# A change to a kernel

A Trainium2 kernel in raw Bass for eight cores. Each change is traced through the code before it is run; then its result is given, and at the end why.

## The inputs

From the reference program:

~~~python
D_MODEL = 1024
BATCH = 8
SEQ = 8192
DEPTH = 1
HEAD_DIM = 64
N_Q_HEADS = 8
N_KV_HEADS = 2
GQA_GROUP = N_Q_HEADS // N_KV_HEADS
D_ATTN = N_Q_HEADS * HEAD_DIM
D_KV = N_KV_HEADS * HEAD_DIM
D_CONV = D_MODEL - D_ATTN
D_MIX = D_ATTN + D_CONV
D_IN = D_ATTN + 2 * D_KV + 3 * D_CONV
WINDOW = 128
BLOCK = 128
CONV_WIDTH = 3
D_FF = 2816
ROPE_THETA = 10000.0
EPS = 1e-6
N_MOD = 6
def setup_inputs(seed: int = 0) -> dict:
    key = jax.random.key(seed)
    ks = jax.random.split(key, 20)
    f32 = jnp.float32
    nrm = lambda k, shape, scale: (jax.random.normal(k, shape, f32) * scale)
    gain = lambda k, shape: 1.0 + 0.05 * jax.random.normal(k, shape, f32)
    L = DEPTH
    return {
        "x": jax.random.normal(ks[0], (BATCH, SEQ, D_MODEL), f32),
        "c": jax.random.normal(ks[1], (BATCH, D_MODEL), f32),
        "positions": jnp.arange(SEQ, dtype=jnp.int32)[None, :]
                     + jax.random.randint(ks[2], (BATCH, 1), 0, 4096, dtype=jnp.int32),
        "ada_w": nrm(ks[3], (L, D_MODEL, N_MOD * D_MODEL), 0.5 * D_MODEL ** -0.5),
        "ada_b": nrm(ks[4], (L, N_MOD * D_MODEL), 0.02),
        "norm1_g": gain(ks[5], (L, D_MODEL)),
        "w_in": nrm(ks[6], (L, D_MODEL, D_IN), D_MODEL ** -0.5),
        "b_in": nrm(ks[7], (L, D_IN), 0.02),
        "conv_w": nrm(ks[8], (L, CONV_WIDTH, D_CONV), CONV_WIDTH ** -0.5),
        "attn_sinks": nrm(ks[9], (L, N_Q_HEADS), 0.5),
        "out_norm_attn_g": gain(ks[10], (L, D_ATTN)),
        "out_norm_conv_g": gain(ks[11], (L, D_CONV)),
        "w_o": nrm(ks[12], (L, D_MIX, D_MODEL), D_MIX ** -0.5),
        "norm2_g": gain(ks[13], (L, D_MODEL)),
        "w_up": nrm(ks[14], (L, D_MODEL, 2 * D_FF), D_MODEL ** -0.5),
        "ffn_conv_w": nrm(ks[15], (L, CONV_WIDTH, D_FF), CONV_WIDTH ** -0.5),
        "ffn_conv_b": nrm(ks[16], (L, D_FF), 0.02),
        "w_down": nrm(ks[17], (L, D_FF, D_MODEL), D_FF ** -0.5),
        "final_norm_g": gain(ks[18], (D_MODEL,)),
    }
~~~

## The kernel

This version passes the check below. Parts that the changes do not touch are left out, as marked.

~~~python
import math
from contextlib import ExitStack
import numpy as np
import concourse.bass as bass
import concourse.mybir as mybir
from concourse.bass_utils import run_bass_kernel_spmd
F32 = mybir.dt.float32
BF16 = mybir.dt.bfloat16
I32 = mybir.dt.int32
AF = mybir.ActivationFunctionType
ALU = mybir.AluOpType
D = 1024
DFF = 2816
NJ = DFF // 128
T = 512
EPS = 1e-6
C1 = 6.28125
C2 = 2 * math.pi - 6.28125
NWI = 2
NWU = 4
NA1 = 3
NWD = 8
DNB = 4
NSG = 4
A_KIND = ["q", "q", "q", "q", "k"] + ["xs", "gb", "gc"] * 4
DELTA = 0.10
MSPAN = 0.84
def staged(n, names, cost):
    for t in range(n + len(names) - 1):
        for s in range(len(names) - 1, -1, -1):
            if 0 <= t - s < n:
                yield names[s], t - s
        yield None, cost
def weight_units():
    yield from (("ada", v, kc) for v in (0, 1) for kc in range(8))
    yield from (("win", p, h) for p in range(9) for h in range(2))
    yield from (("ada", 2, kc) for kc in range(8))
    yield from (("wo", kc, 0) for kc in range(8))
    yield from (("ada", v, kc) for v in (3, 4, 5) for kc in range(8))
    yield from (("wup", j, h) for j in range(4) for h in range(2))
    for t in range(NJ):
        if 0 < t < NJ - 3:
            yield from (("wup", t + 3, h) for h in range(2))
        yield "wdn", t, 0
UNITS = list(weight_units())
def pieces(kind, i):
    for u, (k, p, _) in enumerate(UNITS):
        if k == kind and p == i:
            yield "st", u
# ... lines 50 to 118 left out
        yield None, 1.2
    yield from staged(4, ["tr2", "ev2"], 2.2)
def ffn_order(c):
    for t in range(NJ + 2):
        if t < NJ:
            yield "gate", t
        if t in (1, 2):
            yield "ldx", t - 1
        if 1 <= t < NJ + 1:
            yield "val", t - 1
            yield "conv", t - 1
        if 2 <= t < NJ + 2:
            yield "silu", t - 2
            yield "mul", t - 2
        if c == 0 and 0 < t < NJ - 3:
            yield from pieces("wup", t + 3)
        if c == 0 and t < NJ:
            yield from pieces("wdn", t)
        yield None, 3.6 if 0 < t < NJ else 1.8 if t <= NJ else 0.5
    for ph in range(2):
        for j in range(0, NJ, DNB):
            yield "dn", ph * NJ + j
            yield None, 1.1 * min(DNB, NJ - j)
        for tt in range(4):
            yield "dn_ev", ph * 4 + tt
            if tt % 2 == 1:
                yield None, 1.0
    yield "sq3", 0
    yield None, 1.0
    yield "rstd3", 0
    yield None, 1.0
    for hf in range(2):
        yield "fin", hf
        yield None, 1.0
def schedule(NCH):
    out = [(n, 0, i) for n, i in mixer_order(0) if n is not None]
    ffn = [(n, c, i) for c in range(NCH) for n, i in ffn_order(c)]
    mix = [(n, c, i) for c in range(1, NCH) for n, i in mixer_order(c)]
    TF = sum(i for n, i in ffn_order(0) if n is None)
    TM = sum(i for n, i in mixer_order(1) if n is None)
    tf = tm = 0.0
    fi = mi = 0
    started = 0
    while fi < len(ffn) or mi < len(mix):
        if mi < len(mix) and (fi >= len(ffn) or tm <= tf):
            n, c, i = mix[mi]
            if c != started:
                started = c
                tm = max(tm, c - 1 + DELTA)
                continue
            mi += 1
            if n is None:
                tm += i / TM * MSPAN
            else:
                out.append((n, c, i))
        else:
            n, c, i = ffn[fi]
            fi += 1
            if n is None:
                tf += i / TF
            else:
                out.append((n, c, i))
    return out
def score_tiles(c, qb):
    kbs = (["prev"] if c * 4 + qb > 0 else []) + ["cur"]
    return [(g, kb) for g in range(2) for kb in kbs]
# ... lines 185 to 187 left out
    def use(key, bank):
        uses[key] = (bank, count[bank])
        count[bank] += 1
# ... lines 191 to 211 left out
        elif n in ("atr", "wo"):
# ... lines 213 to 223 left out
def build_nc(S):
    NCH = S // T
# ... lines 226 to 228 left out
    def din(name, shape, dt=F32):
        return nc.dram_tensor(name, shape, dt, kind="ExternalInput").ap()
    x_d = din("x", [S, D])
# ... lines 232 to 254 left out
    out_d = nc.dram_tensor("out", [S, D], F32, kind="ExternalOutput").ap()
    ws_bf = nc.dram_tensor("ws_bf", [9 + NJ, 128, 8 * 256], BF16, kind="Internal").ap()
    wdn_bf = nc.dram_tensor("wdn_bf", [DFF, D], BF16, kind="Internal").ap()
    with ExitStack() as stack:
        def sb(name, shape, dt=F32):
            return stack.enter_context(nc.sbuf_tensor("sb_" + name, shape, dt))
        def sem(name):
            return stack.enter_context(nc.semaphore(name))
        ps = [stack.enter_context(nc.psum_tensor(f"ps{i}", [128, 512], F32)) for i in range(8)]
        psb = [p[:].bitcast(BF16) for p in ps]
        xin = [sb(f"xin{i}", [128, 4, D]) for i in range(2)]
        hTm = sb("hTm", [128, 8, T], BF16)
        hTf = sb("hTf", [128, 8, T], BF16)
        wsi = [sb(f"wsi{i}", [128, 8, 256], BF16) for i in range(NWI)]
        wsu = [sb(f"wsu{i}", [128, 8, 256], BF16) for i in range(NWU)]
        wdn_all = sb("wdn", [128, NWD, 512], BF16)
        wdn = [wdn_all[:, i, :] for i in range(NWD)]
        stg = [sb(f"stg{i}", [128, D]) for i in range(NSG)]
        wd_ob = [sb(f"wd_ob{i}", [128, D], BF16) for i in range(2)]
        Wo_sb = sb("Wo_sb", [128, 8, D], BF16)
        qkraw = sb("qkraw", [128, 5, T], BF16)
        qr = sb("qr", [128, 4, T], BF16)
        kz = [[sb(f"kz{s}{g}", [128, T], BF16) for g in range(2)] for s in range(2)]
        posi = sb("posi", [128, T], I32)
# ... lines 279 to 286 left out
        xn = [pT_all[:, 2 * i:2 * i + 2, :].rearrange("p a t -> p (a t)") for i in range(4)]
# ... lines 288 to 296 left out
        a1b = [sb(f"a1b{i}", [128, T]) for i in range(NA1)]
# ... lines 298 to 301 left out
        stt_ = sb("stt_", [128, 24])
        rs_v = sb("rs_v", [128, 24])
        rs_y = sb("rs_y", [128, 24])
        expo = sb("expo", [128, 8])
        rc_i = sb("rc_i", [128, 4])
        den = sb("den", [128, 8])
        rec = sb("rec", [128, 8])
        junk_m = cbuf[1][:].bitcast(BF16)
        junk_f = a1b[1][:].bitcast(BF16)
        ccol = sb("ccol", [128, 8])
        ca = sb("ca", [128, 8])
        ca_bf = sb("ca_bf", [128, 8], BF16)
        ca_rep = wdn_all[:, 0:2, :].rearrange("p a t -> p (a t)").rearrange("p (k m) -> p k m", k=8)
        adabc = sb("adabc", [128, 32])
        modc = sb("modc", [128, 32])
# ... lines 317 to 327 left out
        gcat = sb("gcat", [128, 8])
# ... lines 329 to 332 left out
        g_b = [hTf[:].rearrange("p k t -> p (k t)").bitcast(F32)[:, 0:D], gfin_b[:]]
# ... lines 334 to 344 left out
        d_small = sem("d_small")
        d_stg = [sem(f"d_stage{i}") for i in range(NSG)]
        d_swi = [sem(f"d_win_out{i}") for i in range(NWI)]
        d_swu = [sem(f"d_wup_out{i}") for i in range(NWU)]
        d_wdo = [sem(f"d_wdown_out{i}") for i in range(2)]
        d_gfin = sem("d_gfin")
        d_x = [[sem(f"d_x{i}{h}") for h in range(2)] for i in range(2)]
        d_xf = [[sem(f"d_xfirst{i}{h}") for h in range(2)] for i in range(2)]
        d_out = [[sem(f"d_out{i}{h}") for h in range(2)] for i in range(2)]
        d_pos = sem("d_pos")
        d_wi = [sem(f"d_wsi{i}") for i in range(NWI)]
        d_wu = [sem(f"d_wsu{i}") for i in range(NWU)]
        d_wd = [sem(f"d_wdn{i}") for i in range(NWD)]
        s_ca = sem("act_ca")
        s_const = sem("dve_const")
        s_ada = sem("pe_ada_shift")
        s_castv = sem("dve_cast")
        s_castp = sem("pool_cast")
        s_mod = sem("dve_mod")
        s_rr = sem("dve_rr")
        s_trig = sem("act_trig")
        s_sq = sem("act_sq")
        s_sqa = sem("act_sq_attn")
        s_sq3 = sem("act_sq_final")
        s_xn = [sem("pool_xn1"), sem("dve_xn2")]
        s_rt = sem("pool_rope")
        s_kz0 = sem("pool_kz0")
        s_uin = sem("pool_conv_in")
        s_uout = sem("pool_conv_out")
        s_c0 = sem("act_conv0")
        s_ysq = sem("act_ysq")
# ... lines 376 to 383 left out
        s_rstd = [sem(f"pool_rstd{w}") for w in range(3)]
# ... lines 385 to 389 left out
        def freed(key):
            b, n = uses[key]
            return ps_free[b], n + 1
        def filled(key):
            b, n = uses[key]
            return ps_full[b], n + 1
        def on_pool(u):
            return UNITS[u][0] in ("ada", "win", "wup")
        def cast(u):
            return (s_castp if on_pool(u) else s_castv), sum(on_pool(x) == on_pool(u) for x in range(u + 1))
        unit_no = {x: u for u, x in enumerate(UNITS)}
        def target(u):
            kind, p, h = UNITS[u]
            if kind == "ada":
                return adasb[p][:, h, :]
            if kind == "wo":
                return Wo_sb[:, p, :]
            if kind == "wdn":
                return wd_ob[p % 2][:]
            buf = wsi[p % NWI] if kind == "win" else wsu[p % NWU]
            return buf[:, 4 * h:4 * h + 4, :].rearrange("p k n -> p (k n)")
        def source(u):
            kind, p, h = UNITS[u]
            if kind == "ada":
                return adaw_d[h * 128:(h + 1) * 128, p * D:(p + 1) * D]
            if kind == "wo":
                return wo_d[p * 128:(p + 1) * 128, :]
            if kind == "wdn":
                return wdn_d[p * 128:(p + 1) * 128, :]
            return (winl_d if kind == "win" else wupl_d)[p, :, h * D:(h + 1) * D]
        def wait_target(e, u):
            kind, p, _ = UNITS[u]
            e.wait_ge(d_stg[u % NSG], 16 * (u // NSG + 1))
            if kind == "ada" and p in (3, 5):
                e.wait_ge(s_ada, 1 if p == 3 else 2)
            elif kind == "ada" and p == 4:
                e.wait_ge(*filled(("g", 0, 1)))
            elif kind == "wo":
                e.wait_ge(*filled(("modc", 0, 0)))
            elif kind == "win" and p >= NWI:
                e.wait_ge(*filled(("win", 0, 2 * (p - NWI) + 1)))
                e.wait_ge(d_swi[p % NWI], 16 * (p // NWI))
            elif kind == "wup" and p >= NWU:
                e.wait_ge(*filled(("val", 0, p - NWU)))
                e.wait_ge(d_swu[p % NWU], 16 * (p // NWU))
            elif kind == "wdn" and p >= 2:
                e.wait_ge(d_wdo[p % 2], 16 * (p // 2))
        def loads(k, first, n):
            return sum(x % n == k % n for x in range(first, k + 1))
        block = stack.enter_context(nc.Block())
        @block.tensor
        def _(e):
            def start_use(key):
                b, n = uses[key]
                if n > 0:
                    e.wait_ge(ps_free[b], n)
                return ps[b], psb[b], ps_full[b]
            e.wait_ge(s_const, 2)
            for n, c, i in order:
# ... lines 449 to 560 left out
                elif n in ("gate", "val"):
# ... lines 562 to 567 left out
                    if n == "gate" and i == 0:
                        for tt in range(4):
                            e.wait_ge(*freed(("tr2", c, tt)))
                    off = 0 if n == "gate" else 128
                    p, _, full = start_use((n, c, i))
# ... lines 573 to 576 left out
                elif n == "dn":
                    ph, j0 = divmod(i, NJ)
                    j1 = min(j0 + DNB, NJ)
                    for tt in range(4):
                        if j0 == 0:
                            start_use(("dn", c, ph * 4 + tt))
                        for j in range(j0, j1):
                            k = (c * 2 + ph) * NJ + j
                            if tt == 0:
                                e.wait_ge(d_wd[k % NWD], 16 * (k // NWD + 1))
                                if ph == 0:
                                    e.wait_ge(*freed(("val", c, j)))
                            ins = e.matmul(ps[tt][:, :], lhsT=fT[:, j, tt * 128:(tt + 1) * 128], rhs=wdn[k % NWD],
                                           start=j == 0, stop=j == NJ - 1)
# ... lines 591 to 595 left out
        def _(e):
            na = 0
            e.wait_ge(d_small, 17 * 16)
            e.activation(out=ca[:], in_=ccol[:], func=AF.Silu).then_inc(s_ca, 1)
            e.activation(out=esink[:], in_=sinks_b[:], func=AF.Exp).then_inc(s_ca, 1)
            for n, c, i in order:
                slot = c % 2
                if n == "trig":
                    e.wait_ge(s_rr, c + 1)
                    if c == 0:
                        e.wait_ge(s_const, 2)
                    e.activation(out=sinT[:], in_=rr[:], func=AF.Sin)
                    na += 1
                    e.activation(out=absr[:], in_=rr[:], func=AF.Abs).then_inc(a_seq, 1)
                    e.wait_ge(a_seq, na)
                    e.activation(out=cosT[:], in_=absr[:], func=AF.Sin, bias=halfpi[:, 0:1], scale=-1.0).then_inc(s_trig, 1)
                elif n == "sq1":
                    e.wait_ge(s_trig, c + 1)
                    for tt in range(4):
                        if tt % 2 == 0:
                            if c < 2:
                                e.wait_ge(d_xf[c][tt // 2], 16)
                            else:
                                e.wait_ge(d_x[slot][tt // 2], 16 * (c // 2))
                        if 8 * c + tt > 0:
                            e.wait_ge(s_sq, 8 * c + tt)
                        e.activation(out=junk_m, in_=xin[slot][:, tt, :], func=AF.Square, scale=1.0 / 32,
                                     accum_out=stt_[:, tt:tt + 1]).then_inc(s_sq, 1)
                elif n == "sq2":
                    for tt in range(4):
# ... lines 626 to 628 left out
                            e.wait_ge(s_sqa, 4 * (c + 1))
                        else:
                            e.wait_ge(s_sq, 8 * c + 4 + tt)
                        e.activation(out=junk_m, in_=xin[slot][:, tt, :], func=AF.Square, scale=1.0 / 32,
                                     accum_out=stt_[:, 4 + tt:5 + tt]).then_inc(s_sq, 1)
                elif n == "sq3":
                    for tt in range(4):
                        e.wait_ge(*freed(("dn", c, tt)))
                        e.wait_ge(*freed(("dn", c, 4 + tt)))
                        if tt == 0:
                            e.wait_ge(*freed(("val", c, NJ - 1)))
                        else:
                            e.wait_ge(s_sq3, 4 * c + tt)
                        e.activation(out=junk_f, in_=xin[slot][:, tt, :], func=AF.Square, scale=1.0 / 32,
                                     accum_out=stt_[:, 8 + tt:9 + tt]).then_inc(s_sq3, 1)
                elif n in ("ev1", "ev2"):
                    hT, ac, sh = (hTm, a1c, sh1) if n == "ev1" else (hTf, a2c, sh2)
                    if c == 0 and i == 0:
                        e.wait_ge(s_mod, 1 if n == "ev1" else 2)
                    key = ("tr1" if n == "ev1" else "tr2", c, i)
                    b, _ = uses[key]
                    e.wait_ge(*filled(key))
                    for kc in (2 * i, 2 * i + 1):
                        ins = e.activation(out=hT[:, kc, :], in_=psb[b][:, (kc % 2) * T:(kc % 2 + 1) * T],
                                           func=AF.Identity, bias=sh[:, kc:kc + 1], scale=ac[:, kc:kc + 1])
                    ins.then_inc(ps_free[b], 1)
                elif n == "win_ev" and i < 17:
# ... lines 656 to 659 left out
                    if kind in ("q", "k"):
                        e.wait_ge(*filled(key))
                        e.activation(out=qkraw[:, i, :], in_=ps[b][:, :], func=AF.Identity,
                                     bias=bcol[:, i:i + 1]).then_inc(ps_free[b], 1)
                    elif kind == "xs":
                        e.wait_ge(*filled(key))
                        if cc >= 2:
                            e.wait_ge(*freed(("win", c, i - 5)))
                        e.activation(out=xs_sb[cc % 2][:], in_=ps[b][:, :], func=AF.Identity,
                                     bias=bcol[:, i:i + 1]).then_inc(ps_free[b], 1)
                    elif kind == "gb":
                        e.wait_ge(*freed(key))
                        e.activation(out=cbuf[cc % 2][:], in_=ub[cc % 2][:, 2:T + 2], func=AF.Copy,
                                     scale=cw[:, cc * 3 + 2:cc * 3 + 3]).then_inc(s_c0, 1)
                    else:
                        e.wait_ge(*freed(key))
                        e.activation(out=ysq[cc][:], in_=yT[:, 4 + cc, :], func=AF.Square).then_inc(s_ysq, 1)
                elif n == "sc":
                    for k in range(len(score_tiles(c, i))):
                        key = ("sc", c, i * 4 + k)
                        b, _ = uses[key]
                        e.wait_ge(*filled(key))
                        e.activation(out=pT[(i * 4 + k) % 8], in_=ps[b][:, :], func=AF.Exp,
                                     scale=0.125).then_inc(ps_free[b], 1)
                elif n == "anorm":
                    e.wait_ge(*freed(("pv", c, 2 * i + 1)))
# ... lines 686 to 688 left out
                    e.activation(out=junk_m[:, 0:512], in_=yat[:], func=AF.Square, scale=512 ** -0.5,
                                 accum_out=stt_[:, 12 + i:13 + i]).then_inc(s_sqa, 1)
                elif n == "aev":
                    key = ("atr", c, i)
                    b, _ = uses[key]
                    e.wait_ge(*filled(key))
                    e.activation(out=yT[:, 0:4, i * 128:(i + 1) * 128],
                                 in_=psb[b][:, 0:512].rearrange("p (k t) -> p k t", k=4),
                                 func=AF.Copy).then_inc(ps_free[b], 1)
                elif n == "conv":
                    k = c * NJ + i
                    b, _ = uses[("gate", c, i)]
                    e.wait_ge(*filled(("gate", c, i)))
                    if k >= NA1:
                        e.wait_ge(*freed(("val", *divmod(k - NA1, NJ))))
                    if c > 0 and i < NA1 and k % NA1 == 1:
                        e.wait_ge(s_sq3, 4 * c)
                    e.activation(out=a1b[k % NA1][:], in_=ps[b][:, :], func=AF.Identity, bias=fcb[:, i:i + 1],
                                 scale=fcw[:, i * 3 + 2:i * 3 + 3])
                    if c > 0 and i == 0:
                        e.wait_ge(s_fixc, 2 * c)
                    e.activation(out=gcar[:, i, :], in_=ps[b][:, T - 2:T], func=AF.Copy).then_inc(s_car, 1)
                elif n == "silu":
                    k = c * NJ + i
                    e.wait_ge(*freed(("gate", c, i)))
                    if c > 0:
                        e.wait_ge(s_fix, k - NJ + 1)
                    e.activation(out=a1b[k % NA1][:], in_=a1b[k % NA1][:], func=AF.Silu).then_inc(s_silu, 1)
        @block.vector
        def _(e):
# ... lines 719 to 732 left out
                for g in range(2):
                    e.memset(kz[s][g][:], 0.0)
            e.wait_ge(s_ca, 2)
            e.tensor_copy(out=ca_bf[:], in_=ca[:]).then_inc(s_const, 1)
            e.tensor_copy(out=ca_rep, in_=ca[:, :].unsqueeze(2).broadcast_to([128, 8, 128])).then_inc(s_const, 1)
            for n, c, i in order:
                slot = sK = c % 2
                if n == "st" and not on_pool(i):
                    kind, p, _ = UNITS[i]
                    wait_target(e, i)
                    if kind == "wo":
                        if p == 0:
                            e.wait_ge(*freed(("g", 0, 1)))
                        e.scalar_tensor_tensor(out=target(i), in0=stg[i % NSG][:], scalar=gcat[:, p:p + 1], in1=g_b[0],
                                               op0=ALU.mult, op1=ALU.mult).then_inc(s_castv, 1)
                    elif kind == "wdn":
                        if p == 0:
                            e.wait_ge(*freed(("g", 1, 1)))
                        e.tensor_tensor(out=target(i), in0=stg[i % NSG][:], in1=g_b[1], op=ALU.mult).then_inc(s_castv, 1)
                elif n == "gev":
                    e.wait_ge(*filled(("g", i, 0)))
                    e.wait_ge(*filled(("g", i, 1)))
                    for h in range(2):
                        b, _ = uses[("g", i, h)]
                        e.tensor_tensor(out=g_b[i][:, h * 512:(h + 1) * 512], in0=ps[b][:, :],
                                        in1=g_b[i][:, h * 512:(h + 1) * 512], op=ALU.add).then_inc(ps_free[b], 1)
                elif n == "mod":
                    k = 16 * i
                    ac, ng = ((a1c, n1g), (a2c, n2g))[i]
                    e.wait_ge(*filled(("modc", 0, i)))
                    e.tensor_tensor(out=modc[:, k:k + 16], in0=ps[0][:, 0:16], in1=adabc[:, k:k + 16],
                                    op=ALU.add).then_inc(ps_free[0], 1)
                    e.wait_ge(*freed(("modc", 0, i)))
                    e.scalar_tensor_tensor(out=ac[:], in0=modc[:, k + 8:k + 16], scalar=1.0, in1=ng[:],
                                           op0=ALU.add, op1=ALU.mult).then_inc(s_mod, 1)
                elif n == "rope_a":
                    e.wait_ge(d_pos, 16 * (c + 1))
# ... lines 770 to 773 left out
                    e.wait_ge(v_seq, nv + 1)
                    e.tensor_scalar(out=ang[:], in0=kf[:], scalar1=invf[:, 0:1], scalar2=None, op0=ALU.mult).then_inc(v_seq, 1)
                    e.wait_ge(v_seq, nv + 2)
                    e.tensor_scalar(out=cosT[:], in0=ang[:], scalar1=1.0 / (2 * math.pi), scalar2=None,
                                    op0=ALU.mult).then_inc(v_seq, 1)
                    e.wait_ge(v_seq, nv + 3)
                    e.tensor_copy(out=posi[:], in_=cosT[:]).then_inc(v_seq, 1)
# ... lines 781 to 783 left out
                elif n == "rope_b":
                    e.wait_ge(v_seq, nv)
                    e.scalar_tensor_tensor(out=rr[:], in0=kf[:], scalar=-C1, in1=ang[:], op0=ALU.mult, op1=ALU.add).then_inc(v_seq, 1)
                    e.wait_ge(v_seq, nv + 1)
                    e.scalar_tensor_tensor(out=rr[:], in0=kf[:], scalar=-C2, in1=rr[:], op0=ALU.mult, op1=ALU.add).then_inc(v_seq, 1)
                    e.wait_ge(v_seq, nv + 2)
                    nv += 2
                    e.tensor_scalar(out=rr[:], in0=rr[:], scalar1=3.1415925, scalar2=-3.1415925, op0=ALU.min,
                                    op1=ALU.max).then_inc(s_rr, 1)
                elif n == "xn2":
                    if i == 0:
                        e.wait_ge(s_rstd[1], c + 1)
                    e.tensor_scalar(out=xn[i], in0=xin[slot][:, i, :], scalar1=rs_y[:, 4 + i:5 + i],
                                    scalar2=None, op0=ALU.mult).then_inc(s_xn[1], 1)
                elif n == "win_ev" and i >= 17:
                    key = ("win", c, i)
                    b, _ = uses[key]
                    e.wait_ge(*filled(key))
                    e.tensor_tensor(out=Vaug[sK][:, i - 17, :, 0:64], in0=ps[b][:, 0:128].rearrange("p (g d) -> p g d", g=2),
                                    in1=bv_b[:].rearrange("p (g d) -> p g d", g=2), op=ALU.add).then_inc(ps_free[b], 1)
                elif n == "win_ev" and A_KIND[i] == "gb":
# ... lines 805 to 808 left out
                    bc = bcol[:, i:i + 1]
                    e.wait_ge(*filled(key))
                    e.wait_ge(*freed(("win", c, i - 1)))
                    if 4 * c + cc >= 2:
# ... lines 813 to 815 left out
                    e.scalar_tensor_tensor(out=ub[s2][:, 2:T + 2], in0=ps[b][:, :], scalar=bc, in1=xs_sb[s2][:],
                                           op0=ALU.add, op1=ALU.mult).then_inc(ps_free[b], 1)
                    e.wait_ge(s_uin, 4 * c + cc + 1)
                    e.wait_ge(s_c0, 4 * c + cc + 1)
                    e.scalar_tensor_tensor(out=cbuf[s2][:], in0=ub[s2][:, 1:T + 1], scalar=cw[:, cc * 3 + 1:cc * 3 + 2],
                                           in1=cbuf[s2][:], op0=ALU.mult, op1=ALU.add).then_inc(v_seq, 1)
                    e.wait_ge(v_seq, nv + 1)
                    e.scalar_tensor_tensor(out=cbuf[s2][:], in0=ub[s2][:, 0:T], scalar=cw[:, cc * 3:cc * 3 + 1],
                                           in1=cbuf[s2][:], op0=ALU.mult, op1=ALU.add).then_inc(v_seq, 1)
                    nv += 2
                elif n == "win_ev" and A_KIND[i] == "gc":
# ... lines 827 to 829 left out
                    e.wait_ge(v_seq, nv)
                    e.wait_ge(*filled(key))
                    e.scalar_tensor_tensor(out=yT[:, 4 + cc, :], in0=ps[b][:, :], scalar=bcol[:, i:i + 1],
                                           in1=cbuf[cc % 2][:], op0=ALU.add, op1=ALU.mult).then_inc(ps_free[b], 1)
                elif n == "rope_ev":
                    key = ("rope_mm", c, i)
# ... lines 836 to 887 left out
                elif n == "conv":
# ... lines 889 to 896 left out
                    e.scalar_tensor_tensor(out=a1[:, 2:T], in0=ps[b][:, 0:T - 2], scalar=fcw[:, i * 3:i * 3 + 1],
                                           in1=a1[:, 2:T], op0=ALU.mult, op1=ALU.add).then_inc(ps_free[b], 1)
                elif n == "mul":
                    k = c * NJ + i
                    b, _ = uses[("val", c, i)]
                    e.wait_ge(s_silu, k + 1)
                    e.wait_ge(*filled(("val", c, i)))
                    e.tensor_tensor(out=fT[:, i, :], in0=a1b[k % NA1][:], in1=ps[b][:, :], op=ALU.mult).then_inc(ps_free[b], 1)
                elif n == "dn_ev":
                    ph, tt = divmod(i, 4)
                    e.wait_ge(*filled(("dn", c, i)))
                    xc = xin[slot][:, tt, ph * 512:(ph + 1) * 512]
                    e.tensor_tensor(out=xc, in0=xc, in1=ps[tt][:, :], op=ALU.add).then_inc(ps_free[tt], 1)
                elif n == "fin":
                    e.wait_ge(s_rstd[2], c + 1)
                    if c == 0 and i == 0:
                        e.wait_ge(d_gfin, 16)
                    for tt in (i * 2, i * 2 + 1):
                        e.scalar_tensor_tensor(out=xin[slot][:, tt, :], in0=xin[slot][:, tt, :], scalar=rs_y[:, 8 + tt:9 + tt],
                                               in1=gfin_b[:], op0=ALU.mult, op1=ALU.mult).then_inc(s_fin, 1)
        @block.gpsimd
        def _(e):
            np_ = 0
            def add_eps(cols, src, np_):
                e.tensor_scalar(out=rs_v[:, cols], in0=src, scalar1=EPS, scalar2=None, op0=ALU.add).then_inc(p_seq, 1)
                e.wait_ge(p_seq, np_ + 1)
                return np_ + 1
            def load_pos(c):
                e.dma_start(out=posi[:], in_=pos_d[0:1, c * T:(c + 1) * T].partition_broadcast(128)).then_inc(d_pos, 16)
            load_pos(0)
            e.wait_ge(s_const, 2)
            for n, c, i in order:
                if n == "st":
                    kind, p, h = UNITS[i]
                    if on_pool(i):
                        wait_target(e, i)
                        e.tensor_copy(out=target(i), in_=stg[i % NSG][:]).then_inc(s_castp, 1)
                    if kind == "wdn":
                        e.wait_ge(*cast(i))
                        e.dma_start(out=wdn_bf[p * 128:(p + 1) * 128, :], in_=wd_ob[p % 2][:]).then_inc(d_wdo[p % 2], 16)
                    elif h == 1 and kind in ("win", "wup"):
                        e.wait_ge(*cast(i))
                        if kind == "win":
# ... lines 940 to 953 left out
                elif n == "silu" and i == NJ - 1 and c + 1 < NCH:
# ... lines 955 to 958 left out
                    e.tensor_tensor(out=gfix[:, :, 1:2], in0=gcar[:, :, 1:2], in1=w0, op=ALU.mult)
                    e.tensor_tensor(out=gfix[:, :, 0:1], in0=gcar[:, :, 0:1], in1=w0, op=ALU.mult)
                    e.tensor_tensor(out=gtmp[:], in0=gcar[:, :, 1:2], in1=w1, op=ALU.mult).then_inc(s_fixc, 1)
                    e.wait_ge(s_fixc, 2 * c + 1)
                    e.tensor_tensor(out=gfix[:, :, 0:1], in0=gfix[:, :, 0:1], in1=gtmp[:], op=ALU.add).then_inc(s_fixc, 1)
                    e.wait_ge(s_fixc, 2 * c + 2)
                elif n == "xn1":
                    if i == 0:
                        e.wait_ge(s_rstd[0], c + 1)
                        if c > 0:
                            e.wait_ge(*filled(("tr2", c - 1, 3)))
                    e.tensor_scalar(out=xn[i], in0=xin[c % 2][:, i, :], scalar1=rs_y[:, i:i + 1],
                                    scalar2=None, op0=ALU.mult).then_inc(s_xn[0], 1)
                elif n == "win_ev" and i < 17 and A_KIND[i] == "gb":
                    cc = (i - 5) // 3
                    s2 = cc % 2
                    if cc >= 2:
                        e.wait_ge(*freed(("win", c, i - 5)))
                    elif c > 0:
# ... lines 978 to 986 left out
                elif n == "rope_ev":
# ... lines 988 to 992 left out
                    if i >= 2:
                        e.wait_ge(s_qk, 5 * c + i - 1)
                    e.tensor_tensor(out=ta[:], in0=qkraw[:, i, :], in1=cosT[:], op=ALU.mult).then_inc(s_rt, 1)
                    e.wait_ge(s_rt, 5 * c + i + 1)
                    e.wait_ge(*freed(("rope_mm", c, i)))
# ... lines 998 to 1006 left out
                elif n in ("rstd1", "rstd2", "rstd3"):
                    w = int(n[-1]) - 1
                    if w < 2:
                        e.wait_ge(s_sq, 8 * c + 4 * w + 4)
                        if c > 0:
                            e.wait_ge(s_xn[w], 4 * c)
                    else:
                        e.wait_ge(s_sq3, 4 * (c + 1))
                        if c > 0:
                            e.wait_ge(s_fin, 4 * c)
                    np_ = add_eps(slice(4 * w, 4 * w + 4), stt_[:, 4 * w:4 * w + 4], np_)
                    e.tensor_tensor(out=rs_y[:, 4 * w:4 * w + 4], in0=rs_v[:, 4 * w:4 * w + 4], in1=expo[:, 0:4],
                                    op=ALU.pow).then_inc(s_rstd[w], 1)
                elif n == "rcs":
                    e.wait_ge(*freed(("css", c, 0)))
# ... lines 1022 to 1028 left out
                    e.tensor_tensor(out=rs_y[:, 12 + i:13 + i], in0=rs_v[:, 12 + i:13 + i], in1=expo[:, 0:1],
                                    op=ALU.pow).then_inc(s_rsa, 1)
                elif n == "fin":
                    t0 = c * T + i * 256
                    e.wait_ge(s_fin, 4 * c + 2 * (i + 1))
                    e.dma_start(out=out_d[t0:t0 + 256, :].rearrange("(t p) d -> p t d", p=128),
                                in_=xin[c % 2][:, i * 2:(i + 1) * 2, :]).then_inc(d_out[c % 2][i], 16)
            for s in range(2):
                for h in range(2):
                    if NCH > s:
                        e.wait_ge(d_out[s][h], 16 * ((NCH - s + 1) // 2))
        @block.sync
        def _(e):
            def small(dst, src):
                e.dma_start(out=dst, in_=src).then_inc(d_small, 16)
            small(ccol[:], ccol_d[:, :])
            small(adabc[:], adabc_d[:, :])
# ... lines 1046 to 1059 left out
            small(g_b[1], adabg_d[1:2, :].partition_broadcast(128))
            def load_x(c, half):
                t0 = c * T + half * 256
                e.dma_start(out=xin[c][:, half * 2:half * 2 + 2, :],
                            in_=x_d[t0:t0 + 256, :].rearrange("(t p) d -> p t d", p=128)).then_inc(d_xf[c][half], 16)
            def load_stage(u):
                e.dma_start(out=stg[u % NSG][:], in_=source(u)).then_inc(d_stg[u % NSG], 16)
            for half in range(2):
                load_x(0, half)
            for u in range(NSG):
                load_stage(u)
            def load_wi(k):
                c, p = divmod(k, 9)
                if c == 1:
                    e.wait_ge(d_swi[p % NWI], 16 * (p // NWI + 1))
                c0, p0 = divmod(k - NWI, 9)
                if c0 == 0:
                    e.wait_ge(d_swi[p0 % NWI], 16 * (p0 // NWI + 1))
                e.wait_ge(*filled(("win", c0, 20 if p0 == 8 else 2 * p0 + 1)))
                e.dma_start(out=wsi[k % NWI][:], in_=ws_bf[p].rearrange("p (k n) -> p k n", k=8)).then_inc(d_wi[k % NWI], 16)
            def load_wu(k):
                c, j = divmod(k, NJ)
                if c == 1:
                    e.wait_ge(d_swu[j % NWU], 16 * (j // NWU + 1))
                c0, j0 = divmod(k - NWU, NJ)
                if c0 == 0:
                    e.wait_ge(d_swu[j0 % NWU], 16 * (j0 // NWU + 1))
                e.wait_ge(*filled(("val", c0, j0)))
                e.dma_start(out=wsu[k % NWU][:], in_=ws_bf[9 + j].rearrange("p (k n) -> p k n", k=8)).then_inc(d_wu[k % NWU], 16)
            def load_wd(k):
# ... lines 1090 to 1095 left out
                if k >= NWD:
# ... lines 1097 to 1099 left out
                    else:
                        e.wait_ge(*filled(("dn", cp0 // 2, cp0 % 2 * 4 + 3)))
                e.dma_start(out=wdn[k % NWD], in_=wdn_bf[j * 128:(j + 1) * 128, ph * 512:(ph + 1) * 512]
                            ).then_inc(d_wd[k % NWD], 16)
            issued = {"wi": 9, "wu": NJ, "wd": 0}
            for n, c, i in order:
# ... lines 1106 to 1112 left out
                elif n == "ada" and i == 5 and NCH > 1:
                    e.wait_ge(*filled(("g", 1, 1)))
                    for half in range(2):
                        load_x(1, half)
                elif n == "win" and i % 2 == 0 and i < 17:
                    upto = min(c * 9 + i // 2 + NWI, 9 * NCH)
                    for k in range(issued["wi"], upto):
                        load_wi(k)
                    issued["wi"] = max(issued["wi"], upto)
                elif n == "ldx" and 0 < c < NCH - 1:
                    e.wait_ge(d_out[(c + 1) % 2][i], 16 * ((c + 1) // 2))
                    t0 = (c + 1) * T + i * 256
                    e.dma_start(out=xin[(c + 1) % 2][:, i * 2:i * 2 + 2, :],
                                in_=x_d[t0:t0 + 256, :].rearrange("(t p) d -> p t d", p=128)).then_inc(d_x[(c + 1) % 2][i], 16)
                elif n == "val":
                    upto = min(c * NJ + i + NWU + 1, NJ * NCH)
                    for k in range(issued["wu"], upto):
                        load_wu(k)
                    issued["wu"] = max(issued["wu"], upto)
                    if c == 0 and i == NJ - 1:
# ... lines 1133 to 1141 left out
def _host_consts():
# ... lines 1143 to 1155 left out
    invf = np.tile(inv, 4)[:, None].astype(np.float32)
    return ident, rperm, masks, invf
def _col(v):
    v = np.asarray(v, dtype=np.float32)
    return np.ascontiguousarray(v.reshape(-1, 128).T)
# ... lines 1161 to 1185 left out
    val = w_up[:, DFF:].reshape(8, 128, NJ, 128)
# ... lines 1187 to 1219 left out
def run(x, c, positions, shared, n_cores, S):
    nc = build_nc(S)
    in_maps = []
    for b in range(n_cores):
        m = dict(shared)
        m["x"] = np.ascontiguousarray(np.asarray(x[b], np.float32))
        m["pos"] = np.ascontiguousarray(np.asarray(positions[b], np.int32)[None, :])
        m["ccol"] = _col(np.asarray(c[b], np.float32))
        in_maps.append(m)
    res = run_bass_kernel_spmd(nc, in_maps, core_ids=list(range(n_cores)))
    return np.stack([np.asarray(r["out"], np.float32) for r in res.results], axis=0), res
def kernel(x, c, positions, ada_w, ada_b, norm1_g, w_in, b_in, conv_w, attn_sinks, out_norm_attn_g, out_norm_conv_g,
           w_o, norm2_g, w_up, ffn_conv_w, ffn_conv_b, w_down, final_norm_g):
    x = np.asarray(x)
    B, S, _ = x.shape
    shared = _prep_shared(ada_w, ada_b, norm1_g, w_in, b_in, conv_w, attn_sinks, out_norm_attn_g, out_norm_conv_g, w_o,
                          norm2_g, w_up, ffn_conv_w, ffn_conv_b, w_down, final_norm_g)
    out, _ = run(x, np.asarray(c), np.asarray(positions), shared, B, S)
    return out.astype(np.float32)
~~~

## The check

Each version is built for the chip and then run in the instruction-level simulator with its race detector on. The run must end, and the outputs must be finite and agree with the reference within bounds. A version can fail by a data race, a semaphore race, a deadlock, NaN or inf, wrong values, a read of memory that it has not written, or a refusal by the build. The simulator fills memory that was never written with NaN and refuses most reads of bytes that still belong to an earlier tile.

## Change 1, to the kernel above

~~~diff
--- before.py
+++ after.py
@@ -122,11 +122,18 @@
     for t in range(NJ + 2):
         if t < NJ:
             yield "gate", t
-        if t in (1, 2):
-            yield "ldx", t - 1
+        if c > 0 and t in (8, 10):
+            yield "ldx", t // 2 - 4
         if 1 <= t < NJ + 1:
             yield "val", t - 1
             yield "conv", t - 1
+        if c > 0 and t in (1, 2):
+            yield "sq3", 2 * t - 2
+            yield "sq3", 2 * t - 1
+        if c > 0 and t == 2:
+            yield "rstd3", 0
+        if c > 0 and t in (3, 4):
+            yield "fin", t - 3
         if 2 <= t < NJ + 2:
             yield "silu", t - 2
             yield "mul", t - 2
@@ -138,21 +145,18 @@
     for ph in range(2):
         for j in range(0, NJ, DNB):
             yield "dn", ph * NJ + j
+            if c == 0 and ph == 1 and j < 2 * DNB:
+                yield "ldx", j // DNB
             yield None, 1.1 * min(DNB, NJ - j)
         for tt in range(4):
             yield "dn_ev", ph * 4 + tt
             if tt % 2 == 1:
                 yield None, 1.0
-    yield "sq3", 0
-    yield None, 1.0
-    yield "rstd3", 0
-    yield None, 1.0
-    for hf in range(2):
-        yield "fin", hf
-        yield None, 1.0
+LAST = [("sq3", 0), ("sq3", 1), ("sq3", 2), ("sq3", 3), ("rstd3", 0), ("fin", 0), ("fin", 1)]
 def schedule(NCH):
     out = [(n, 0, i) for n, i in mixer_order(0) if n is not None]
-    ffn = [(n, c, i) for c in range(NCH) for n, i in ffn_order(c)]
+    ffn = [(n, c - (n in ("sq3", "rstd3", "fin")), i) for c in range(NCH) for n, i in ffn_order(c)]
+    ffn += [(n, NCH - 1, i) for n, i in LAST]
     mix = [(n, c, i) for c in range(1, NCH) for n, i in mixer_order(c)]
     TF = sum(i for n, i in ffn_order(0) if n is None)
     TM = sum(i for n, i in mixer_order(1) if n is None)
@@ -262,14 +266,14 @@
             return stack.enter_context(nc.semaphore(name))
         ps = [stack.enter_context(nc.psum_tensor(f"ps{i}", [128, 512], F32)) for i in range(8)]
         psb = [p[:].bitcast(BF16) for p in ps]
-        xin = [sb(f"xin{i}", [128, 4, D]) for i in range(2)]
+        xin = [sb(f"xin{i}", [128, 4, D]) for i in range(3)]
         hTm = sb("hTm", [128, 8, T], BF16)
         hTf = sb("hTf", [128, 8, T], BF16)
         wsi = [sb(f"wsi{i}", [128, 8, 256], BF16) for i in range(NWI)]
         wsu = [sb(f"wsu{i}", [128, 8, 256], BF16) for i in range(NWU)]
         wdn_all = sb("wdn", [128, NWD, 512], BF16)
         wdn = [wdn_all[:, i, :] for i in range(NWD)]
-        stg = [sb(f"stg{i}", [128, D]) for i in range(NSG)]
+        stg = [xin[2][:, i, :] for i in range(NSG)]
         wd_ob = [sb(f"wd_ob{i}", [128, D], BF16) for i in range(2)]
         Wo_sb = sb("Wo_sb", [128, 8, D], BF16)
         qkraw = sb("qkraw", [128, 5, T], BF16)
@@ -307,7 +311,7 @@
         den = sb("den", [128, 8])
         rec = sb("rec", [128, 8])
         junk_m = cbuf[1][:].bitcast(BF16)
-        junk_f = a1b[1][:].bitcast(BF16)
+        junk_f = xn[0]
         ccol = sb("ccol", [128, 8])
         ca = sb("ca", [128, 8])
         ca_bf = sb("ca_bf", [128, 8], BF16)
@@ -348,9 +352,9 @@
         d_swu = [sem(f"d_wup_out{i}") for i in range(NWU)]
         d_wdo = [sem(f"d_wdown_out{i}") for i in range(2)]
         d_gfin = sem("d_gfin")
-        d_x = [[sem(f"d_x{i}{h}") for h in range(2)] for i in range(2)]
+        d_x = [[sem(f"d_x{i}{h}") for h in range(2)] for i in range(3)]
         d_xf = [[sem(f"d_xfirst{i}{h}") for h in range(2)] for i in range(2)]
-        d_out = [[sem(f"d_out{i}{h}") for h in range(2)] for i in range(2)]
+        d_out = [[sem(f"d_out{i}{h}") for h in range(2)] for i in range(3)]
         d_pos = sem("d_pos")
         d_wi = [sem(f"d_wsi{i}") for i in range(NWI)]
         d_wu = [sem(f"d_wsu{i}") for i in range(NWU)]
@@ -366,7 +370,7 @@
         s_sq = sem("act_sq")
         s_sqa = sem("act_sq_attn")
         s_sq3 = sem("act_sq_final")
-        s_xn = [sem("pool_xn1"), sem("dve_xn2")]
+        s_xn = [sem("dve_xn1"), sem("dve_xn2")]
         s_rt = sem("pool_rope")
         s_kz0 = sem("pool_kz0")
         s_uin = sem("pool_conv_in")
@@ -599,7 +603,7 @@
             e.activation(out=ca[:], in_=ccol[:], func=AF.Silu).then_inc(s_ca, 1)
             e.activation(out=esink[:], in_=sinks_b[:], func=AF.Exp).then_inc(s_ca, 1)
             for n, c, i in order:
-                slot = c % 2
+                slot = c % 3
                 if n == "trig":
                     e.wait_ge(s_rr, c + 1)
                     if c == 0:
@@ -616,7 +620,7 @@
                             if c < 2:
                                 e.wait_ge(d_xf[c][tt // 2], 16)
                             else:
-                                e.wait_ge(d_x[slot][tt // 2], 16 * (c // 2))
+                                e.wait_ge(d_x[slot][tt // 2], 16 * ((c + 1) // 3))
                         if 8 * c + tt > 0:
                             e.wait_ge(s_sq, 8 * c + tt)
                         e.activation(out=junk_m, in_=xin[slot][:, tt, :], func=AF.Square, scale=1.0 / 32,
@@ -632,15 +636,14 @@
                         e.activation(out=junk_m, in_=xin[slot][:, tt, :], func=AF.Square, scale=1.0 / 32,
                                      accum_out=stt_[:, 4 + tt:5 + tt]).then_inc(s_sq, 1)
                 elif n == "sq3":
-                    for tt in range(4):
-                        e.wait_ge(*freed(("dn", c, tt)))
-                        e.wait_ge(*freed(("dn", c, 4 + tt)))
-                        if tt == 0:
-                            e.wait_ge(*freed(("val", c, NJ - 1)))
-                        else:
-                            e.wait_ge(s_sq3, 4 * c + tt)
-                        e.activation(out=junk_f, in_=xin[slot][:, tt, :], func=AF.Square, scale=1.0 / 32,
-                                     accum_out=stt_[:, 8 + tt:9 + tt]).then_inc(s_sq3, 1)
+                    e.wait_ge(*freed(("dn", c, i)))
+                    e.wait_ge(*freed(("dn", c, 4 + i)))
+                    if i == 0:
+                        e.wait_ge(*filled(("tr2", min(c + 1, NCH - 1), 3)))
+                    if 4 * c + i > 0:
+                        e.wait_ge(s_sq3, 4 * c + i)
+                    e.activation(out=junk_f, in_=xin[slot][:, i, :], func=AF.Square, scale=1.0 / 32,
+                                 accum_out=stt_[:, 8 + i:9 + i]).then_inc(s_sq3, 1)
                 elif n in ("ev1", "ev2"):
                     hT, ac, sh = (hTm, a1c, sh1) if n == "ev1" else (hTf, a2c, sh2)
                     if c == 0 and i == 0:
@@ -736,19 +739,19 @@
             e.tensor_copy(out=ca_bf[:], in_=ca[:]).then_inc(s_const, 1)
             e.tensor_copy(out=ca_rep, in_=ca[:, :].unsqueeze(2).broadcast_to([128, 8, 128])).then_inc(s_const, 1)
             for n, c, i in order:
-                slot = sK = c % 2
+                slot, sK = c % 3, c % 2
                 if n == "st" and not on_pool(i):
                     kind, p, _ = UNITS[i]
                     wait_target(e, i)
                     if kind == "wo":
                         if p == 0:
                             e.wait_ge(*freed(("g", 0, 1)))
-                        e.scalar_tensor_tensor(out=target(i), in0=stg[i % NSG][:], scalar=gcat[:, p:p + 1], in1=g_b[0],
+                        e.scalar_tensor_tensor(out=target(i), in0=stg[i % NSG], scalar=gcat[:, p:p + 1], in1=g_b[0],
                                                op0=ALU.mult, op1=ALU.mult).then_inc(s_castv, 1)
                     elif kind == "wdn":
                         if p == 0:
                             e.wait_ge(*freed(("g", 1, 1)))
-                        e.tensor_tensor(out=target(i), in0=stg[i % NSG][:], in1=g_b[1], op=ALU.mult).then_inc(s_castv, 1)
+                        e.tensor_tensor(out=target(i), in0=stg[i % NSG], in1=g_b[1], op=ALU.mult).then_inc(s_castv, 1)
                 elif n == "gev":
                     e.wait_ge(*filled(("g", i, 0)))
                     e.wait_ge(*filled(("g", i, 1)))
@@ -790,11 +793,16 @@
                     nv += 2
                     e.tensor_scalar(out=rr[:], in0=rr[:], scalar1=3.1415925, scalar2=-3.1415925, op0=ALU.min,
                                     op1=ALU.max).then_inc(s_rr, 1)
-                elif n == "xn2":
+                elif n in ("xn1", "xn2"):
+                    w = int(n == "xn2")
                     if i == 0:
-                        e.wait_ge(s_rstd[1], c + 1)
-                    e.tensor_scalar(out=xn[i], in0=xin[slot][:, i, :], scalar1=rs_y[:, 4 + i:5 + i],
-                                    scalar2=None, op0=ALU.mult).then_inc(s_xn[1], 1)
+                        e.wait_ge(s_rstd[w], c + 1)
+                        if w == 0 and c > 0:
+                            e.wait_ge(*filled(("tr2", c - 1, 3)))
+                        if w == 0 and c > 1:
+                            e.wait_ge(s_sq3, 4 * (c - 1))
+                    e.tensor_scalar(out=xn[i], in0=xin[slot][:, i, :], scalar1=rs_y[:, 4 * w + i:4 * w + i + 1],
+                                    scalar2=None, op0=ALU.mult).then_inc(s_xn[w], 1)
                 elif n == "win_ev" and i >= 17:
                     key = ("win", c, i)
                     b, _ = uses[key]
@@ -930,7 +938,7 @@
                     kind, p, h = UNITS[i]
                     if on_pool(i):
                         wait_target(e, i)
-                        e.tensor_copy(out=target(i), in_=stg[i % NSG][:]).then_inc(s_castp, 1)
+                        e.tensor_copy(out=target(i), in_=stg[i % NSG]).then_inc(s_castp, 1)
                     if kind == "wdn":
                         e.wait_ge(*cast(i))
                         e.dma_start(out=wdn_bf[p * 128:(p + 1) * 128, :], in_=wd_ob[p % 2][:]).then_inc(d_wdo[p % 2], 16)
@@ -962,13 +970,6 @@
                     e.wait_ge(s_fixc, 2 * c + 1)
                     e.tensor_tensor(out=gfix[:, :, 0:1], in0=gfix[:, :, 0:1], in1=gtmp[:], op=ALU.add).then_inc(s_fixc, 1)
                     e.wait_ge(s_fixc, 2 * c + 2)
-                elif n == "xn1":
-                    if i == 0:
-                        e.wait_ge(s_rstd[0], c + 1)
-                        if c > 0:
-                            e.wait_ge(*filled(("tr2", c - 1, 3)))
-                    e.tensor_scalar(out=xn[i], in0=xin[c % 2][:, i, :], scalar1=rs_y[:, i:i + 1],
-                                    scalar2=None, op0=ALU.mult).then_inc(s_xn[0], 1)
                 elif n == "win_ev" and i < 17 and A_KIND[i] == "gb":
                     cc = (i - 5) // 3
                     s2 = cc % 2
@@ -1032,11 +1033,11 @@
                     t0 = c * T + i * 256
                     e.wait_ge(s_fin, 4 * c + 2 * (i + 1))
                     e.dma_start(out=out_d[t0:t0 + 256, :].rearrange("(t p) d -> p t d", p=128),
-                                in_=xin[c % 2][:, i * 2:(i + 1) * 2, :]).then_inc(d_out[c % 2][i], 16)
-            for s in range(2):
+                                in_=xin[c % 3][:, i * 2:(i + 1) * 2, :]).then_inc(d_out[c % 3][i], 16)
+            for s in range(3):
                 for h in range(2):
                     if NCH > s:
-                        e.wait_ge(d_out[s][h], 16 * ((NCH - s + 1) // 2))
+                        e.wait_ge(d_out[s][h], 16 * ((NCH - s + 2) // 3))
         @block.sync
         def _(e):
             def small(dst, src):
@@ -1063,7 +1064,7 @@
                 e.dma_start(out=xin[c][:, half * 2:half * 2 + 2, :],
                             in_=x_d[t0:t0 + 256, :].rearrange("(t p) d -> p t d", p=128)).then_inc(d_xf[c][half], 16)
             def load_stage(u):
-                e.dma_start(out=stg[u % NSG][:], in_=source(u)).then_inc(d_stg[u % NSG], 16)
+                e.dma_start(out=stg[u % NSG], in_=source(u)).then_inc(d_stg[u % NSG], 16)
             for half in range(2):
                 load_x(0, half)
             for u in range(NSG):
@@ -1119,11 +1120,12 @@
                     for k in range(issued["wi"], upto):
                         load_wi(k)
                     issued["wi"] = max(issued["wi"], upto)
-                elif n == "ldx" and 0 < c < NCH - 1:
-                    e.wait_ge(d_out[(c + 1) % 2][i], 16 * ((c + 1) // 2))
-                    t0 = (c + 1) * T + i * 256
-                    e.dma_start(out=xin[(c + 1) % 2][:, i * 2:i * 2 + 2, :],
-                                in_=x_d[t0:t0 + 256, :].rearrange("(t p) d -> p t d", p=128)).then_inc(d_x[(c + 1) % 2][i], 16)
+                elif n == "ldx" and c + 2 < NCH:
+                    if c > 0:
+                        e.wait_ge(d_out[(c - 1) % 3][i], 16 * ((c - 1) // 3 + 1))
+                    t0 = (c + 2) * T + i * 256
+                    e.dma_start(out=xin[(c + 2) % 3][:, i * 2:i * 2 + 2, :],
+                                in_=x_d[t0:t0 + 256, :].rearrange("(t p) d -> p t d", p=128)).then_inc(d_x[(c + 2) % 3][i], 16)
                 elif n == "val":
                     upto = min(c * NJ + i + NWU + 1, NJ * NCH)
                     for k in range(issued["wu"], upto):
~~~

### Trace

1. Hunks in order.
- `ffn_order`: for c = 0, `ldx` moves into the second down-projection phase; for c > 0 it moves to t = 8 and 10. `sq3`, `rstd3` and `fin` move to t = 1..4 of the next chunk.
- `LAST` and `schedule`: these three names get chunk c - 1, and the final chunk's set is appended.
- `xin` grows to three slots, and `stg` becomes four rows of `xin[2]`.
- `junk_f` moves from `a1b[1]` to `xn[0]`.
- `d_x` and `d_out` grow to three slots; one semaphore is renamed for `xn1`.
- ScalarE: `slot = c % 3`, the `d_x` count changes, and `sq3` becomes one tile per entry with a `tr2` wait.
- VectorE: `slot, sK = c % 3, c % 2`, and `xn1` arrives here.
- `stg` operands lose `[:]` in the casts and in `load_stage`.
- GpSimd: `xn1` leaves, and the output uses `c % 3`.
- Sync: `ldx` loads chunk c + 2.

2. Space and names. `stg` held 4 × 4096 bytes per partition and the third `xin` slot adds 4 × 4096, so the sum does not grow. `xn` is built before `junk_f = xn[0]`. Each `xn` entry spans two 512-column bf16 rows, 1024 columns, which fits the Square output. `stg[i]` is a `[128, 1024]` F32 view, legal for DMA, VectorE and GpSimd.

3. `xin` counts. Chunk 2 waits `d_x[2]` at 16 * (3 // 3) = 16, chunk 3 waits slot 0 at 16 * (4 // 3) = 16, and chunk 5 waits slot 2 at 32. Chunks 0 and 1 use `d_xf`, so these counts match. For c = 1, `ldx` loads chunk 3 into slot 0 after `d_out[0][i]` reaches 16, the store of chunk 0. For c = 4 it loads chunk 6 into slot 0 after 16 * (3 // 3 + 1) = 32, chunk 3's store. The tail waits with NCH = 16 are 6, 5 and 5 stores, from (16 - s + 2) // 3. All agree.

4. Can the load of chunk 2 overwrite a staging row still to be cast? `UNITS` has 16 + 18 + 8 + 8 + 24 + 8 + 58 = 140 entries; the last four, 136..139, are `wdn` 18..21 in rows 0..3. For c = 0, `ldx` has no wait of its own. A sync-queue wait on `d_wdo` for those units would close it, because the store follows `e.wait_ge(*cast(i))`. Such a wait would stand in `load_wd` lines 1090 to 1095, which are left out. This stays undecided on the printed lines.

5. `xn1` on VectorE. It waits `s_rstd[0]`, and for c > 0 also `filled(("tr2", c - 1, 3))`. For c > 1, `e.wait_ge(s_sq3, 4 * (c - 1))` covers chunks 0..c - 2, the junk writes to `xn[0]` before this chunk's mixer. Its position against `rope_b` on VectorE is in `mixer_order`, partly left out. Columns `4 * w + i` give 0..3 and 4..7, as before.

6. `sq3` reads and writes. It waits both halves' `dn` frees for tile i, so the residual is complete. The wait on `tr2` of chunk c + 1 protects `xn[0]` from being overwritten before the transposes read it. That mixer ends near c + 0.94, ahead of FFN c + 1, so the `tr2` entries stand earlier in the order. `stt_[:, 8 + i]` is next written after `dn_ev` of the following chunk, which VectorE runs after the previous `fin`; that `fin` waited `s_rstd[2]`. This write-after-read closes.

7. Which remaining waits name `s_sq3`? The removed junk buffer was `a1b[1]`, and its guard in ScalarE's `conv` branch is outside every hunk:
`if c > 0 and i < NA1 and k % NA1 == 1:`
`    e.wait_ge(s_sq3, 4 * c)`.
It protected `a1b[1]` from the old junk write. It is still executed, so its value must be reachable from the new position of `sq3`.

8. Run it. At c = 0 the condition is false. At c = 1, k = 22 + i with `NA1 = 3`: i = 0 gives 22 % 3 = 1, so the guard is true at the chunk's first `conv`, with threshold 4. `s_sq3` is incremented only by ScalarE's `sq3` instructions, one per tile, so 4 requires all four tiles of chunk 0.

9. Where are those four in ScalarE's program? `ffn_order(1)` at t = 1 yields `val` 0, `conv` 0, and only after these `sq3` 0 and `sq3` 1. At t = 2 it yields `conv` 1, then `sq3` 2 and 3. `schedule` renames them to chunk 0 but preserves the order within `ffn`. The engine loops over `order`, so chunk 0's `sq3` come after `conv` (1, 0). Nothing places them earlier, since the old block at the end of `ffn_order(0)` is deleted.

10. Can ScalarE go past the wait? The PSUM page of the Trainium skill makes the ScalarE queue strict FIFO. `s_sq3` is 0 when `conv` (1, 0) waits for 4, and the instructions that would raise it are behind it on the same engine. No other engine increments it. ScalarE stops for ever; VectorE then lacks `conv` and `silu` results, and GpSimd stalls at `rstd3`, which needs `s_sq3` at 4.

11. Is the case reached? S = 8192 and T = 512 give NCH = 16. Any run with at least two chunks reaches chunk 1's `conv` 0. Later chunks would add to it: for c = 2, k = 44 + i, 46 % 3 = 1 at i = 2 (t = 3), after the four `sq3`, so that one is satisfiable. For c = 3, k = 66 + i hits at i = 1 (t = 2), where only two of the four tiles precede it. Chunk 1 is met first and suffices.

12. Weighing. The leftover `s_sq3` guard in `conv` makes ScalarE wait on its own later instructions, on every schedule with two chunks. The staging overlap of step 4 would come slightly earlier, at the end of chunk 0, but is only possible and depends on unseen waits. The other accesses close. The forecast is a deadlock at `conv` of chunk 1, tile 0.

Verdict before the run: it deadlocks (chance of passing: 3 in 100).

### Result

The version deadlocked.

~~~text
DeadlockException: Deadlock detected!
simulate(): machine quiescent with 5 timeline(s) still parked — deadlock:
  Core 0: ACT waits for an instruction of its own.
  Core 0: ACT is stuck at I-20325 (EventSemaphore, just before kernel.py:709): act_sq_final (Sem171) is 0 and must be >= 4. ACT I-20332 (Activation, kernel.py:645) would add 1, but comes 7 instructions after this wait, on the same engine; 63 more instructions would add to it.
  Core 0: DVE is stuck at I-25640 (EventSemaphore, just before kernel.py:901): act_carry (Sem182) is 22 and must be >= 23. ACT I-20328 (Activation, kernel.py:713) would add 1, but comes 3 instructions after I-20325, where ACT is stuck; 329 more instructions would add to it.
  Core 0: PL is stuck at I-31458 (EventSemaphore, just before kernel.py:960): ps0_free (Sem108) is 15 and must be >= 16. DVE I-25643 (TensorScalarPtr, kernel.py:905) would add 1, but comes 3 instructions after I-25640, where DVE is stuck; 194 more instructions would add to it.
  Core 0: PE is stuck at I-2165 (EventSemaphore, just before kernel.py:578): ps0_free (Sem108) is 15 and must be >= 16. DVE I-25643 (TensorScalarPtr, kernel.py:905) would add 1, but comes 3 instructions after I-25640, where DVE is stuck; 194 more instructions would add to it.
  Core 0: SP is stuck at I-34139 (EventSemaphore, just before kernel.py:1089): ps3_full (Sem103) is 13 and must be >= 14. PE I-2182 (Matmult, kernel.py:578) would add 1, but comes 17 instructions after I-2165, where PE is stuck; 194 more instructions would add to it.
~~~

## Trying a fix

Steps 7 to 10 found this fault. The message's ACT wait, act_sq_final at 0 against 4, is the `s_sq3` guard in ScalarE's `conv`; kernel.py:645, seven instructions behind, is chunk 0's first `sq3`. With `junk_f` in `xn[0]`, the guard protects nothing and must go.

~~~diff
--- before.py
+++ after.py
@@ -705,6 +705,4 @@
                     if k >= NA1:
                         e.wait_ge(*freed(("val", *divmod(k - NA1, NJ))))
-                    if c > 0 and i < NA1 and k % NA1 == 1:
-                        e.wait_ge(s_sq3, 4 * c)
                     e.activation(out=a1b[k % NA1][:], in_=ps[b][:, :], func=AF.Identity, bias=fcb[:, i:i + 1],
                                  scale=fcw[:, i * 3 + 2:i * 3 + 3])
~~~

Without the guard ScalarE reaches the moved `sq3` entries, and each `a1b` write still waits for the `val` free of its previous user. The junk writes in `xn[0]` keep their own waits on `tr2` and, in `xn1`, on `s_sq3`. The other printed waits look backwards in the order. The risk is the second fault of step 4: chunk 2's load may meet an uncast staging row if `load_wd` lacks the likely `d_wdo` waits. Chance of passing: 82 in 100.

The patched version passed the check.

The run confirms that the deadlock is gone and that no race or wrong value appears in the simulator; the patched version was not run on a chip. The patch cures the fault: it removes a wait that had lost its buffer, adds no order and gives up no part of the change. The risk named in the forecast, chunk 2's load meeting an uncast staging row, did not show, although the waits in `load_wd` remain unseen.

## Why change 1 failed

The rule that decides the case comes from the code and the message: an engine that waits for a count which cannot be reached without an increment of its own later instruction never passes. The PSUM page of the Trainium skill makes ScalarE's queue strict FIFO, so a chip would hang too (not run).

Before the change the guard was safe, because all four squares of chunk 0 stood ahead of chunk 1's `conv` 0, and it was needed, because `junk_f` aliased `a1b[1]`.

The trace in hindsight. The forecast was right; steps 7 to 9 decided it.

Step 10 is false in "GpSimd stalls at `rstd3`, which needs `s_sq3` at 4": the message has PL waiting for `ps0_free` at 16 (it is 15), to be raised by DVE I-25643, the `conv` instruction. That PL wait likely stands in left-out lines.

Step 4 rested on the left-out lines of `load_wd` and stayed open. The patched version keeps that reuse of the staging rows unchanged and passed, so the simulator found no race there; for the chip this is not settled. The `xn` shape in step 2 also rested partly on the left-out `pT_all`.

To carry over. When work is moved later in one engine's program, find every remaining wait on its semaphore. For a wait on that same engine, step through the first chunks on paper and check that the increments it needs from that engine still precede it. If the scratch buffer has moved too, check whether the wait still protects anything.
